# A change to a kernel

A Trainium2 kernel in raw Bass for eight cores. Each change is traced through the code before it is run; then its result is given, and at the end why.

## The inputs

From the reference program:

~~~python
D_MODEL = 2048
BATCH = 4
SEQ = 2048
DEPTH = 1
HEAD_DIM = 128
N_Q_HEADS = 8
N_KV_HEADS = 2
Q_PER_KV = N_Q_HEADS // N_KV_HEADS
ATTN_WIDTH = N_Q_HEADS * HEAD_DIM
KV_WIDTH = N_KV_HEADS * HEAD_DIM
FOURIER_GROUPS = 8
FOURIER_GROUP_DIM = 128
FOURIER_WIDTH = FOURIER_GROUPS * FOURIER_GROUP_DIM
MIX_WIDTH = ATTN_WIDTH + FOURIER_WIDTH
IN_WIDTH = ATTN_WIDTH + 2 * KV_WIDTH + FOURIER_WIDTH
Q_BLOCK = 128
GRID_W = 64
ROPE_THETA = 10000.0
ROPE_PAIRS = HEAD_DIM // 4
D_FF = 5632
CONV_WIDTH = 3
EPS = 1e-6
kernel_name = "hybrid_attn_fourier_convffn_encoder"
def setup_inputs(seed: int = 0) -> dict:
    key = jax.random.key(seed)
    ks = jax.random.split(key, 16)
    f32 = jnp.float32
    def nrm(k, shape, fan_in):
        return jax.random.normal(k, shape, f32) * (fan_in ** -0.5)
    def gain(k, shape):
        return 1.0 + 0.02 * jax.random.normal(k, shape, f32)
    return {
        "x": jax.random.normal(ks[0], (BATCH, SEQ, D_MODEL), f32),
        "norm1_g": gain(ks[1], (DEPTH, D_MODEL)),
        "w_in": nrm(ks[2], (DEPTH, D_MODEL, IN_WIDTH), D_MODEL),
        "q_norm_g": gain(ks[3], (DEPTH, HEAD_DIM)),
        "k_norm_g": gain(ks[4], (DEPTH, HEAD_DIM)),
        "w_fmix": nrm(ks[5], (DEPTH, FOURIER_GROUPS, FOURIER_GROUP_DIM, FOURIER_GROUP_DIM), FOURIER_GROUP_DIM),
        "attn_out_g": gain(ks[6], (DEPTH, ATTN_WIDTH)),
        "fourier_out_g": gain(ks[7], (DEPTH, FOURIER_WIDTH)),
        "w_out": nrm(ks[8], (DEPTH, MIX_WIDTH, D_MODEL), MIX_WIDTH),
        "norm2_g": gain(ks[9], (DEPTH, D_MODEL)),
        "w_up": nrm(ks[10], (DEPTH, D_MODEL, 2 * D_FF), D_MODEL),
        "conv_w": nrm(ks[11], (DEPTH, CONV_WIDTH, 2 * D_FF), CONV_WIDTH),
        "conv_b": 0.01 * jax.random.normal(ks[12], (DEPTH, 2 * D_FF), f32),
        "w_down": nrm(ks[13], (DEPTH, D_FF, D_MODEL), D_FF),
        "final_g": gain(ks[14], (D_MODEL,)),
    }
~~~

## The kernel

This version passes the check below. Parts that the changes do not touch are left out, as marked.

~~~python
import collections
from contextlib import ExitStack
import numpy as np
import ml_dtypes
import concourse.bass as bass
import concourse.mybir as mybir
from concourse.bass_utils import run_bass_kernel_spmd
F32 = mybir.dt.float32
BF16 = mybir.dt.bfloat16
F8 = mybir.dt.float8e4
AF = mybir.ActivationFunctionType
ALU = mybir.AluOpType
AX = mybir.AxisListType
D = 2048
S = 2048
T = 1024
NOWN = T + 2
NF = 257
UT = T + 4
HD = 128
NH = 8
# ... lines 22 to 28 stand in the diff
NST = 4
WK_AT = [0, 1, 2, 4, 6, 8, 10, 12, 14, 16]
WV_AT = [0, 2, 4, 8, 12, 16]
POSTS = [("k", t, 0) for t in range(8)] + [("q", t, 0) for t in range(9)]
for _t in range(8):
    POSTS += [("q", _t, 1), ("k", 8 + _t, 0)]
POSTS.append(("q", 8, 1))
ROPE_ROWS = [t if kind == "k" else (t if t < 8 else 16) for kind, t, _ in POSTS]
RING = [("post", p) for p in range(4, 17)] + [("f", t) for t in range(8)]
RING += [("post", p) for p in range(17, 34)] + [("fold", i) for i in range(16)]
RING_OF = {what: n for n, what in enumerate(RING)}
# ... lines 40 to 66 left out
    at = {p: [] for p in range(NPAIR + LAG)}
# ... lines 68 to 100 left out
FILL_AT, LATER_AT, FILL_USERS, FILL_USER = _fill_plan()
# ... lines 102 to 107 left out
FILL_FREED = []
# ... lines 109 to 122 left out
def fill_freed_dve(what):
    who, value = FILL_FREED[FILL_USER[what]]
# ... lines 125 to 132 left out
PW = [(0, 342), (342, 342), (684, 342)]
W0_TILES = [(4, (2,)), (5, (3,)), (6, (2,)), (0, (2, 3)), (1, (0,)), (2, (1,)), (3, (2,)), (7, (4, 5))]
W0_ADDS = {4: (1,), 5: (2,), 6: (3,), 0: (4, 5), 1: (6,), 2: (7,), 3: (8,), 7: (9, 10)}
N_W0 = 10
W_UNITS = [(dc, wi) for cbk, wi in ((1, 0), (1, 1), (1, 2), (2, 0), (3, 0), (2, 1), (3, 1), (2, 2), (3, 2))
# ... lines 138 to 140 left out
def _wout_plan():
    sums, squares, parts = [], [], []
    waiting, todo = [], []
    for m, (dc, wi) in enumerate(W_UNITS):
        now = []
        if len(waiting) > (1 if dc > 12 else 0):
            now.append(waiting.pop(0))
# ... lines 148 to 152 left out
        else:
            squares.append([])
            waiting.append((dc, wi))
        parts.append(todo[:3])
        del todo[:3]
    assert waiting == [(14, 2), (15, 2)] and not todo
    return sums, squares, parts
W_SUMS, W_SQUARES, W_PARTS = _wout_plan()
SQF_ORDER = [u for us in W_SQUARES for u in us]
SQF_AT = {u: i for i, u in enumerate(SQF_ORDER)}
SQF_RING = {}
for _u in SQF_ORDER:
    if _u[0]:
        SQF_RING[_u] = len(SQF_RING)
U2_VALUE = {(0, k): k + 1 for k in range(16)}
# ... lines 168 to 197 stand in the diff
    if col0 == 512:
        return [(0, 1, 0, 1), (1, 127, 511, -1)]
    return [(0, 128, 1024 - col0, -1)]
def z_first(t):
    return (128 * (t - 4), 1) if t >= 4 else (1 + 128 * (3 - t), 2)
class Mark:
    def __init__(self, sem):
        self.sem = sem
        self.n = 0
    def up(self):
        self.n += 1
        return self.n
def build_program():
    nc = bass.Bass("TRN2", target_bir_lowering=False)
    def dram(name, shape, dt=F32, kind="ExternalInput"):
        return nc.dram_tensor(name, list(shape), dt, kind=kind).ap()
# ... lines 214 to 234 left out
    wup_d = dram("wup", [128, 22 * 8192])
    wdn_d = dram("wdn", [128, 44 * 2048])
# ... lines 237 to 240 left out
    with es:
        arena = es.enter_context(nc.sbuf_tensor("arena", [128, ARENA_BYTES // 4], F32))
        psum = es.enter_context(nc.psum_tensor("psum", [128, 4096], F32))
        def sem(name):
            return es.enter_context(nc.semaphore(name))
        def at(off, nbytes, dtype=F32, shape=None, **dims):
            ap = arena[:, off // 4:(off + nbytes + 3) // 4]
            if dtype != F32:
                ap = ap.bitcast(dtype)
            return ap.rearrange(shape, **dims) if shape else ap
        def ps(bank, n=512, off=0):
            return psum[:, bank * 512 + off:bank * 512 + off + n]
# ... lines 253 to 256 left out
        R_SLOT, R_F, R_Q, R_MIX, R_A, R_C = 0, 49152, 81920, 114944, 147840, 207744
        slots = [at(R_SLOT + i * 16384, 16384, BF16) for i in range(3)]
        slots_kc = [s_.rearrange("p (k c) -> p k c", c=512) for s_ in slots]
        ident = at(R_C, 256, BF16)
        cw = at(R_C + 256, 1056)
        cb = at(R_C + 1312, 352)
# ... lines 263 to 314 left out
        wx = at(R_A, 16384, BF16)
        wx_kc = wx.rearrange("p (k c) -> p k c", c=512)
        hT = at(R_F, 16 * 4104, F32, "p (k t) -> p k t", t=1026)
        fcp = at(R_F + 6 * 4104, 4096)
        sqj = at(R_F + 6 * 4104 + 4096, 2048, BF16)
        acc = at(R_A + 44800, 4104)
        rT = at(R_A + 48904, 4104)
        sqf = [at(R_A + 53008 + i * 1376, 1376) for i in range(2)]
        sqb3 = [at(R_A + 55760 + i * 688, 688, BF16) for i in range(3)]
# ... lines 324 to 334 stand in the diff
        accd = at(R_A + 21504, 2048)
        accdb = at(R_A + 23552, 1024, BF16)
        rd = [at(R_A + 24576 + i * 2048, 2048) for i in range(3)]
        def post_src(p):
            kind, t, _ = POSTS[p]
# ... lines 340 to 345 left out
        def post_col(p):
            kind, t, _ = POSTS[p]
# ... lines 348 to 350 left out
        d_g1, d_gk, d_gq, d_id, d_small = (sem(n_) for n_ in ("d_g1", "d_gk", "d_gq", "d_id", "d_small"))
        d_stg = [sem(f"d_stg{i}") for i in range(4)]
        d_wk = [sem(f"d_wk{i}") for i in range(9)]
        d_wv = [sem(f"d_wv{i}") for i in range(5)]
        d_rope = [sem(f"d_rope{i}") for i in range(4)]
        d_win0, d_win1, d_win3, d_win4 = (sem(f"d_win{i}") for i in (0, 1, 3, 4))
# ... lines 357 to 372 stand in the diff
        s_zD, s_on, s_sqr, s_ssum, s_atm = (sem(n_) for n_ in ("s_zD", "s_on", "s_sqr", "s_ssum", "s_atm"))
        s_ems, s_fn, s_sqh, s_hss, s_hf = (sem(n_) for n_ in ("s_ems", "s_fn", "s_sqh", "s_hss", "s_hf"))
# ... lines 375 to 381 stand in the diff
            w3 = slots_kc[0]
            w2 = slots_kc[1]
            for k in range(16):
                e.wait_ge(s_xcv, k + 1)
                if k in WK_AT:
                    e.wait_ge(d_wk[WK_AT.index(k)], 16)
# ... lines 388 to 395 left out
                e.matmul(ps(7, 1, 8)[0:66, :], xsq[k % 4][:, T:T + 66], onec, start=False, stop=k == 15,
                         skip_group_check=True).then_inc(s_xst, 1)
# ... lines 398 to 403 left out
            for k in range(16):
                if k in WV_AT:
                    e.wait_ge(d_wv[WV_AT.index(k)], 16)
# ... lines 407 to 410 left out
            def ring_tile(n):
# ... lines 412 to 416 left out
                else:
                    before, j = RING[n - 5]
# ... lines 419 to 448 left out
            def tail(j):
                _, rows, heads = post_src(j)
# ... lines 451 to 667 left out
            def first_block(t):
                banks = dict(W0_TILES)[t]
                edge = t in (0, 7)
                c0, n = (1 + t * 128 if t else 0), (129 if edge else 128)
# ... lines 672 to 723 left out
            def norm_sum(dc, wi):
                c0, n = PW[wi]
                b = 6 + wi % 2
                q = 4 * wi + dc - 12
                if dc == 12:
                    e.wait_ge(s_accb, wi + 1)
                    e.matmul(ps(b, n), ones, accb[:, c0:c0 + n], start=True, stop=False)
                e.wait_ge(s_sqb, q + 1)
                e.matmul(ps(b, n), ones, sqb3[q % 3][:, 0:n], start=False, stop=dc == 15).then_inc(s_smm, 1)
            for m_, (dc, wi) in enumerate(W_UNITS):
                c0, n = PW[wi]
                if (dc, wi) == (4, 0):
                    e.wait_ge(d_wx, 16)
                elif (dc, wi) == (8, 0):
                    e.wait_ge(d_wo2, 16)
                elif (dc, wi) == (12, 0):
                    e.wait_ge(d_wo3, 16)
                e.wait_ge(s_wh, (6, 7, 8, 5)[m_] if m_ < 4 else N_W0 + m_ - 3)
                w = wx_kc if dc < 8 else slots_kc[0 if dc < 12 else 1]
                for fc in range(16):
                    m = e.matmul(ps(m_ % 4, n), w[:, fc, (dc % 4) * 128:(dc % 4 + 1) * 128], mixT[:, fc, c0:c0 + n],
                                 start=fc == 0, stop=fc == 15)
# ... lines 746 to 833 stand in the diff
            def last_sum(wv, j):
                if wv == 1:
                    e.wait_ge(s_fb, j + 1)
                    e.matmul(ps(5, 320), ones, sqb[j % 4][:, 0:320], start=j == 0, stop=j == 15).then_inc(s_fm, 1)
# ... lines 838 to 842 left out
            for dc in range(16):
                e.wait_ge(s_fh, 16 + dc - 5)
                last_mms(ps(FIN_RING[(16 + dc) % 6], 320), dc, 512, 320, 0, nch).then_inc(s_fd, 1)
# ... lines 846 to 865 left out
        def _(e):
# ... lines 867 to 896 left out
            def post(p):
                kind, t, _ = POSTS[p]
# ... lines 899 to 962 left out
            def out_norm(i):
# ... lines 964 to 966 left out
                e.activation(junkq, pout, AF.Square, accum_out=stat[:, c:c + 1], saturate=False,
                             scale=RT_1024).then_inc(s_astep, 1)
# ... lines 969 to 1002 left out
            def norm_root(wi):
                c0, n = PW[wi]
                e.wait_ge(s_smm, 4 * wi + 4)
                e.activation(rT[:, c0:c0 + n], ps(6 + wi % 2, n), AF.Ln, bias=epsc, scale=1.0 / D).then_inc(s_astep, 1)
                e.wait_ge(s_astep, step.up())
                e.activation(rT[:, c0:c0 + n], rT[:, c0:c0 + n], AF.Exp, scale=-0.5).then_inc(s_rT, 1)
            e.wait_ge(s_wh, N_W0)
            for m_, (dc, wi) in enumerate(W_UNITS):
# ... lines 1011 to 1013 left out
                for d_, w_ in W_SQUARES[m_]:
                    c0, n = PW[w_]
                    hv = hT[:, d_, c0:c0 + n]
                    if d_ == 0:
                        e.activation(acc[:, c0:c0 + n], hv, AF.Square)
                        continue
                    if d_ > 3:
                        e.wait_ge(s_wh, W_ADD[(d_, w_)])
# ... lines 1022 to 1024 left out
                    e.activation(sqf[i % 2][:, 0:n], hv, AF.Square).then_inc(s_sqf, 1)
                if dc >= 12:
                    c0, n = PW[wi]
                    q = 4 * wi + dc - 12
                    e.wait_ge(s_wh, W_ADD[(dc, wi)])
                    if q >= 3:
# ... lines 1031 to 1051 stand in the diff
                e.activation(rd[wv][:, 0:n], ps(bank, n), AF.Ln, bias=epsc, scale=1.0 / D).then_inc(s_astep, 1)
                e.wait_ge(s_astep, step.up())
                e.activation(rd[wv][:, 0:n], rd[wv][:, 0:n], AF.Exp, scale=-0.5).then_inc(s_rd, 1)
            for dc in range(16):
# ... lines 1056 to 1058 left out
                e.activation(accd if dc == 0 else sqd[dc % 3], hT[:, dc, 1:513], AF.Square).then_inc(s_fq, 1)
            for dc in range(16):
# ... lines 1061 to 1066 left out
                e.activation(sqb[dc % 4][:, 0:320], hT[:, dc, 513:833], AF.Square).then_inc(s_fb, 1)
# ... lines 1068 to 1081 left out
        def _(e):
# ... lines 1083 to 1109 left out
            def post(p):
                bank, rows, heads = post_src(p)
                n = heads * 128
                _, r = post_ss(p)
# ... lines 1114 to 1268 left out
            def first_add(t):
                banks = dict(W0_TILES)[t]
                edge = t in (0, 7)
                c0, n = (1 + t * 128 if t else 0), (129 if edge else 128)
                for i, value in enumerate(W0_ADDS[t]):
                    a, b = (2 * i, 2 * i + 2) if edge else (0, 4)
                    hv = hT[:, a:b, c0:c0 + n]
# ... lines 1276 to 1312 left out
            def norm_part(wi, k):
                c0, n = PW[wi]
                dst, src, r_ = u2T[:, k, c0:c0 + n], hT[:, k, c0:c0 + n], rT[:, c0:c0 + n]
                if wi == 1:
                    dst = u2T[:, k, c0:c0 + 346].rearrange("p (s c) -> p s c", c=173)[:, :, 0:171]
                    src, r_ = src.rearrange("p (s c) -> p s c", c=171), r_.rearrange("p (s c) -> p s c", c=171)
                elif wi == 2:
                    dst = u2T[:, k, c0 + 2:c0 + 2 + n]
# ... lines 1321 to 1325 left out
                if (wi, k) == (1, 15):
                    e.wait_ge(s_u2, U2_VALUE[(1, 15)])
                    for to, at_ in ((513, 515), (514, 512)):
                        e.tensor_scalar(u2T[:, :, to:to + 1], u2T[:, :, at_:at_ + 1], hm[:, 1:2], None,
                                        ALU.mult).then_inc(s_u2, 1)
            e.wait_ge(d_small, 80)
            for m_, (dc, wi) in enumerate(W_UNITS):
                c0, n = PW[wi]
                hv = hT[:, dc, c0:c0 + n]
                if dc == 12:
                    e.wait_ge(s_acc, SQF_RING[(11, wi)] + 1)
                    e.tensor_copy(accb[:, c0:c0 + n], acc[:, c0:c0 + n]).then_inc(s_accb, 1)
                e.wait_ge(s_wu, m_ + 1)
                if wi == 0:
                    e.wait_ge(d_hx[dc], 16)
                e.tensor_tensor(hv, ps(m_ % 4, n), hv, ALU.add).then_inc(s_wh, 1)
                for d_, w_ in W_SQUARES[m_]:
                    if d_ == 0:
                        continue
                    s0, n_ = PW[w_]
                    i = SQF_RING[(d_, w_)]
                    if i:
                        e.wait_ge(s_acc, i)
                    e.wait_ge(s_sqf, i + 1)
                    e.tensor_tensor(acc[:, s0:s0 + n_], acc[:, s0:s0 + n_], sqf[i % 2][:, 0:n_],
# ... lines 1351 to 1381 stand in the diff
                e.tensor_tensor(hv, ps(FIN_RING[m_ % 6], (dc1 - dc0) * n).rearrange("p (d t) -> p d t", t=n), hv,
                                ALU.add).then_inc(s_fh, 1)
            def square_sum(j):
# ... lines 1385 to 1387 left out
                e.tensor_tensor(accd if j < 15 else accdb, accd, sqd[j % 3], ALU.add).then_inc(s_fa, 1)
            def scale_out(dc, wv):
                t0, n = FIN_W[wv]
                hv = hT[:, dc, 1 + t0:1 + t0 + n]
# ... lines 1392 to 1395 left out
                e.scalar_tensor_tensor(hv, hv, gFT[:, dc:dc + 1], rd[wv][:, 0:n], ALU.mult, ALU.mult).then_inc(s_y, 1)
# ... lines 1397 to 1418 left out
        def _(e):
            def weights(dst, src, done):
                e.dma_start(out=dst, in_=src, max_dma_last_dim=8192).then_inc(done, 16)
# ... lines 1422 to 1430 left out
            def table(r):
# ... lines 1432 to 1436 left out
                e.tensor_tensor(ropet[r % 4], ropet[r % 4], gq_bc if POSTS[r][0] == "q" else gk_bc,
                                ALU.mult).then_inc(s_rpm, 1)
# ... lines 1439 to 1446 left out
            weights(slots[2], win_d[:, 8192:2 * 8192], d_win1)
# ... lines 1448 to 1450 left out
            weights(slots[2], win_d[:, 3 * 8192:4 * 8192], d_win3)
            e.dma_start(out=wfb, in_=wf_d).then_inc(d_wf, 16)
            e.wait_ge(s_tile, tile_value(("fold", 15)))
            weights(slots[2], wout_d[:, 0:8192], d_wo0)
            e.wait_ge(s_z, 32)
            weights(wx, wout_d[:, 8192:2 * 8192], d_wx)
# ... lines 1457 to 1483 stand in the diff
            for k in (0, 2):
                e.dma_start(out=stg[k], in_=xo_d[:, k * NOWN:(k + 1) * NOWN]).then_inc(d_stg[k], 16)
            for k in range(4, 16):
                e.wait_ge(s_sq, k - 3)
# ... lines 1488 to 1532 left out
            def result(dc0, dc1, wv):
                t0, n = FIN_W[wv]
# ... lines 1535 to 1555 left out
def _const_tables(half):
    own, mir, oth, halo = _token_order(half)
    slots = np.concatenate([mir, oth])
# ... lines 1559 to 1570 left out
    for par in range(2):
        i = 2 * kk + par
        ang = 2.0 * np.pi * ((jj[:, None] * i[None, :]) % S) / S
        sg = np.where((jj + par) % 2 == 1, 1.0 - 2.0 * half, 1.0)[:, None] * (1.0 - 2.0 * par)
# ... lines 1575 to 1588 left out
    return np.concatenate([cc, ns], axis=1).astype(ml_dtypes.bfloat16)
# ... lines 1590 to 1592 left out
def _tile_rows(w, ncols_blk):
# ... lines 1594 to 1596 left out
    a = w.reshape(nk, 128, nb, ncols_blk).transpose(1, 2, 0, 3)
    return np.ascontiguousarray(a).reshape(128, nb * nk * ncols_blk)
def prep_inputs(x, norm1_g, w_in, q_norm_g, k_norm_g, w_fmix, attn_out_g, fourier_out_g, w_out, norm2_g,
# ... lines 1600 to 1603 left out
    w_out0 = np.asarray(w_out, f32)[0]
    w_up0 = np.asarray(w_up, f32)[0]
    w_dn0 = np.asarray(w_down, f32)[0]
    conv_w0 = np.asarray(conv_w, f32)[0]
# ... lines 1608 to 1623 stand in the diff
    ccs = _channel_dft()
    ident = np.eye(128, dtype=f32).astype(ml_dtypes.bfloat16)
    tabs = [_const_tables(0), _const_tables(1)]
    common = {
        "ccs": ccs, "ident": ident,
        "g1T": np.ascontiguousarray(np.asarray(norm1_g, f32)[0].reshape(16, 128).T),
        "g2T": np.ascontiguousarray(np.asarray(norm2_g, f32)[0].reshape(16, 128).T),
        "gFT": np.ascontiguousarray(np.asarray(final_g, f32).reshape(16, 128).T),
        "gaT": np.ascontiguousarray(np.asarray(attn_out_g, f32)[0].reshape(8, 128).T), "gfT": np.ascontiguousarray(np.asarray(fourier_out_g, f32)[0].reshape(8, 128).T),
        "gq2": _with_swap(q_norm_g), "gk2": _with_swap(k_norm_g),
        "cb": cb_t, "wf": wf_t, "win": win_t, "wout": wout_t, "wup": wup_t, "wdn": wdn_t,
    }
    in_maps = []
    for c in range(8):
        b, half = c // 2, c % 2
# ... lines 1639 to 1654 left out
def kernel(**inputs):
# ... lines 1656 to 1661 left out
    for c in range(8):
        b, half = c // 2, c % 2
# ... lines 1664 to 1666 left out
~~~

## The check

Each version is built for the chip and then run in the instruction-level simulator with its race detector on. The run must end, and the outputs must be finite and agree with the reference within bounds. A version can fail by a data race, a semaphore race, a deadlock, NaN or inf, wrong values, a read of memory that it has not written, or a refusal by the build. The simulator fills memory that was never written with NaN and refuses most reads of bytes that still belong to an earlier tile.

## Change 1, to the kernel above

~~~diff
--- before.py
+++ after.py
@@ -22,7 +22,7 @@
 DFF = 5632
 NCH = DFF // 128
 EPS = 1e-6
-FFB = [(0, 12), (12, 12), (24, 12), (36, 8)]
+BLOCKS = [(0, 4), (4, 8), (12, 8), (20, 8), (28, 8), (36, 8)]
 SCALE = 1.0 / float(np.sqrt(HD))
 RT_HD = 1.0 / float(np.sqrt(HD))
 RT_1024 = 1.0 / float(np.sqrt(1024))
@@ -168,30 +168,47 @@
 U2_VALUE.update({(1, k): 17 + k for k in range(16)})
 U2_VALUE["edges"] = 34
 U2_VALUE.update({(2, k): 35 + k for k in range(16)})
-UD_LOADS = []
-UD_STEPS = []
-for _fb, (_c0, _n) in enumerate(FFB):
-    _first = _c0 // 2 + (1 if _fb else 0)
-    for _b in range(_first, (_c0 + _n) // 2):
-        UD_STEPS.append(("up", _b))
-    if _fb < 3:
-        UD_STEPS.append(("up", (_c0 + _n) // 2))
-    UD_STEPS.append(("down", _fb))
-for _kind, _i in UD_STEPS:
-    UD_LOADS += [("up", _i, 0)] if _kind == "up" else [("down", _i, q) for q in range(4 if _i < 3 else 2)]
-UD_AT = {w: r for r, w in enumerate(UD_LOADS)}
+PRODUCTS = ("m1", "m6", "m7", "m5", "m2", "m3", "m4")
+QUADS = ("11", "12", "21", "22")
+TAPS = [QUADS] + [("22", "11", "12", "21")] * (NCH - 1)
+def product_value(c, name):
+    return QUADS.index(name) + 1 if c == 0 else 4 + 7 * (c - 1) + PRODUCTS.index(name) + 1
+def tap_value(c, quad):
+    return 4 * c + TAPS[c].index(quad) + 1
+def conv_value(c, quad):
+    return 8 * c + 2 * TAPS[c].index(quad) + 2
+def sum_value(c, quad):
+    return 3 * (c - 1) + ("22", "12", "21").index(quad) + 1
+N_DOWN = 32 * (len(BLOCKS) - 1)
+DOWN_PLACES = (0, 2, 4, 5, 3)
+FIRST_PLACES = (2, 3, 4, 5, 5)
+def _down_plan():
+    plan = {c: [] for c in range(NCH)}
+    n = 0
+    for b in range(1, len(BLOCKS)):
+        c0, size = BLOCKS[b]
+        counts = [4] * size if b < len(BLOCKS) - 1 else [5, 5, 5, 5, 5, 5, 2, 0]
+        for i, count in enumerate(counts):
+            for place in sorted((DOWN_PLACES if i else FIRST_PLACES)[:count]):
+                plan[c0 + i].append((place, n))
+                n += 1
+    assert n == N_DOWN
+    return plan
+DOWN_PLAN = _down_plan()
+def down_at(c, place):
+    return [n for p, n in DOWN_PLAN[c] if p == place]
+def down_loads_at(c):
+    return [n // 4 + 1 for _, n in DOWN_PLAN[c] if n % 4 == 0 and 2 <= n // 4 + 1 < N_DOWN // 4]
+def down_col(load):
+    c0, n = BLOCKS[load // 8]
+    return c0 * 2048 + (load % 8) * n * 256
+def last_col(q):
+    return BLOCKS[-1][0] * 2048 + q * BLOCKS[-1][1] * 512
+def act_slot(c):
+    return c % 16
 FIN_W = ((0, 512), (512, 320), (832, 192))
 FIN_RING = (6, 7, 0, 1, 2, 3)
 Y_AFTER = (2, 2, 3, 3, 3, 3, 2, 0)
-def ud_slot(r):
-    return (2 + r) % 3
-def ud_value(r):
-    return 16 * (r // 3 + 1)
-def down_col(fb, q):
-    c0, n = FFB[fb]
-    return (c0 * 4 + q * n) * 512
-def act_slot(c):
-    return c % 16
 def own_map(col0):
     if col0 < 512:
         return [(0, 128, 512 + col0, 1)]
@@ -324,11 +341,28 @@
         accb = at(R_A + 57824, 2052, BF16)
         u2T = at(R_A, 32 * UT, BF16, "p (k t) -> p k t", t=UT)
         actT = at(R_MIX, 32768, BF16, "p (c t) -> p c t", t=1024)
-        tmps = [at(R_A + 32 * UT + i * 4112, 4112) for i in range(2)]
-        sg = at(R_A + 32 * UT + 8224, 4096)
-        tmp3 = [t_[:, 0:1026].rearrange("p (w c) -> p w c", c=342) for t_ in tmps]
-        tmp2 = [t_.rearrange("p (s c) -> p s c", c=514)[:, :, 0:512] for t_ in tmps]
-        sg2 = sg.rearrange("p (s c) -> p s c", c=512)
+        u_a = [[u2T[:, 8 * j:8 * j + 8, 514 * i:514 * i + 514] for j in range(2)] for i in range(2)]
+        t_a = [at(R_A + 32896 + i * 8224, 8224, BF16, "p (k t) -> p k t", t=514) for i in range(3)]
+        S1, S2, S4 = t_a
+        S3 = u_a[1][0]
+        up_w = [at(R_SLOT + 32768 + i * 8192, 8192, BF16, "p (q k c) -> p q k c", q=4, c=128) for i in range(2)]
+        T1, T2, T4 = (at(R_SLOT + i * 2048, 2048, BF16, "p (k c) -> p k c", c=128) for i in range(3))
+        down_w = [at(R_SLOT + 8192 + i * 4096, 4096, BF16, "p (j c) -> p j c", c=256) for i in range(2)]
+        last_w = [at(R_SLOT + off, 8192, BF16, "p (j c) -> p j c", c=512) for off in (8192, 32768, 40960, 0)]
+        gate, value = (at(R_SLOT + 16384 + i * 4096, 4096, F32, "p (h t) -> p h t", h=2) for i in range(2))
+        m1s = [at(R_SLOT + 24576 + i * 2064, 2064, F32, "p (s c) -> p s c", c=258) for i in range(2)]
+        u2s = at(R_SLOT + 28704, 2064, F32, "p (s c) -> p s c", c=258)
+        ws = at(R_A + 57568, 2064, F32, "p (s c) -> p s c", c=258)
+        def group(g):
+            return psum[:, 1024 * g:1024 * g + 1024].rearrange("p (s c) -> p s c", c=512)[:, :, 0:258]
+        def quad_src(c, quad):
+            if c == 0:
+                return group(QUADS.index(quad))
+            return {"11": group(0), "12": m1s[c % 2], "21": u2s, "22": ws}[quad]
+        def quad_dst(quad):
+            return (gate if quad[1] == "1" else value)[:, int(quad[0]) - 1].rearrange("p (s c) -> p s c", c=256)
+        def quad_channel(c, quad):
+            return c if quad[1] == "1" else NCH + c
         sqd = [at(R_A + i * 2048, 2048) for i in range(3)]
         sqb = [at(R_A + 6144 + i * 768, 768, BF16) for i in range(4)]
         hg = at(R_A + 9216, 12288, F32, "p (k t) -> p k t", t=192)
@@ -357,16 +391,18 @@
         d_wf, d_dft, d_ccs, d_rk, d_gain = (sem(n_) for n_ in ("d_wf", "d_dft", "d_ccs", "d_rk", "d_gain"))
         d_wo0, d_wx, d_wo2, d_wo3 = (sem(n_) for n_ in ("d_wo0", "d_wx", "d_wo2", "d_wo3"))
         d_hx = [sem(f"d_hx{i}") for i in range(16)]
-        d_ud = [sem(f"d_ud{i}") for i in range(3)]
+        d_up = [sem(f"d_up{i}") for i in range(2)]
+        d_dn = [sem(f"d_dn{i}") for i in range(2)]
+        d_last = [sem(f"d_last{i}") for i in range(4)]
         d_y = [sem(f"d_y{i}") for i in range(4)]
         s_xst, s_tile, s_trn, s_ab = (sem(n_) for n_ in ("s_xst", "s_tile", "s_trn", "s_ab"))
         s_s, s_pv, s_z, s_om = (sem(n_) for n_ in ("s_s", "s_pv", "s_z", "s_om"))
-        s_w0, s_wu, s_smm, s_up, s_dn = (sem(n_) for n_ in ("s_w0", "s_wu", "s_smm", "s_up", "s_dn"))
+        s_w0, s_wu, s_smm, s_m, s_dn = (sem(n_) for n_ in ("s_w0", "s_wu", "s_smm", "s_m", "s_dn"))
         s_fd, s_fs, s_fm = (sem(n_) for n_ in ("s_fd", "s_fs", "s_fm"))
         s_sq, s_r1, s_fev, s_r, s_tail = (sem(n_) for n_ in ("s_sq", "s_r1", "s_fev", "s_r", "s_tail"))
         s_foc, s_abe, s_exp, s_zA = (sem(n_) for n_ in ("s_foc", "s_abe", "s_exp", "s_zA"))
         s_afin, s_eroot, s_fnm, s_hroot = (sem(n_) for n_ in ("s_afin", "s_eroot", "s_fnm", "s_hroot"))
-        s_sqf, s_sqb, s_rT, s_ct, s_sg = (sem(n_) for n_ in ("s_sqf", "s_sqb", "s_rT", "s_ct", "s_sg"))
+        s_sqf, s_sqb, s_rT, s_m1, s_ct, s_sg = (sem(n_) for n_ in ("s_sqf", "s_sqb", "s_rT", "s_m1", "s_ct", "s_sg"))
         s_fq, s_fb, s_rd, s_astep = (sem(n_) for n_ in ("s_fq", "s_fb", "s_rd", "s_astep"))
         s_const, s_xcv, s_v1, s_fevD = (sem(n_) for n_ in ("s_const", "s_xcv", "s_v1", "s_fevD"))
         s_qn, s_rot, s_qr, s_fo, s_fold = (sem(n_) for n_ in ("s_qn", "s_rot", "s_qr", "s_fo", "s_fold"))
@@ -375,7 +411,8 @@
         s_wh, s_acc, s_accb, s_u2 = (sem(n_) for n_ in ("s_wh", "s_acc", "s_accb", "s_u2"))
         s_cv, s_act, s_dh, s_fh, s_fa, s_y, s_vstep = (sem(n_) for n_ in ("s_cv", "s_act", "s_dh", "s_fh", "s_fa",
                                                                          "s_y", "s_vstep"))
-        s_rpm = sem("s_rpm")
+        s_ts, s_u2s, s_ws, s_quad, s_tv = (sem(n_) for n_ in ("s_ts", "s_u2s", "s_ws", "s_quad", "s_tv"))
+        s_rpm, s_tp = sem("s_rpm"), sem("s_tp")
         block = es.enter_context(nc.Block())
         @block.tensor
         def _(e):
@@ -746,88 +783,113 @@
                 m.then_inc(s_wu, 1)
                 for unit in W_SUMS[m_]:
                     norm_sum(*unit)
-            def up_sweep(c, gv, wi):
-                c0 = 342 * wi
-                w = slots[ud_slot(UD_AT[("up", c // 2, 0)])].rearrange("p (k j c) -> p k j c", j=4, c=128)
+            def first_quad(quad, half):
+                i, j = int(quad[0]) - 1, int(quad[1]) - 1
+                c0 = 514 * i + 256 * half
                 for k in range(16):
-                    if c == 0:
-                        if (wi, gv) == (0, 0):
-                            if k == 9:
-                                norm_sum(14, 2)
-                                norm_sum(15, 2)
-                            if k == 0 or k > 8:
-                                e.wait_ge(s_u2, U2_VALUE[(1, max(k, 8))])
-                        elif (wi, gv, k) == (1, 0, 0):
-                            e.wait_ge(s_u2, U2_VALUE["edges"])
-                        elif (wi, gv) == (2, 0):
-                            e.wait_ge(s_u2, U2_VALUE[(2, k)])
-                    m = e.matmul(ps(3 * gv + wi, 344), w[:, k, 2 * (c % 2) + gv, :], u2T[:, k, c0:c0 + 344],
-                                 start=k == 0, stop=k == 15)
-                if wi == 2:
-                    m.then_inc(s_up, 1)
-            def up_block(b):
-                r = UD_AT[("up", b, 0)]
-                e.wait_ge(d_ud[ud_slot(r)], ud_value(r))
-                for c in (2 * b, 2 * b + 1):
-                    if c == 0:
-                        e.wait_ge(s_wh, N_W0 + len(W_UNITS) - 3)
-                        for wi in range(3):
-                            for gv in range(2):
-                                if (wi, gv) == (0, 1):
-                                    e.wait_ge(s_wh, N_W0 + len(W_UNITS))
-                                up_sweep(c, gv, wi)
-                        continue
-                    for gv in range(2):
-                        e.wait_ge(s_cv, 4 * (c - 1) + 2 * gv + 2)
-                        for wi in range(3):
-                            up_sweep(c, gv, wi)
-            def down_block(fb):
-                cbase, nch = FFB[fb]
-                e.wait_ge(s_act, cbase + nch)
-                for q in range(4):
-                    r = UD_AT[("down", fb, q)]
-                    w = slots[ud_slot(r)][:, 0:nch * 512].rearrange("p (j c) -> p j c", c=512)
-                    e.wait_ge(d_ud[ud_slot(r)], ud_value(r))
-                    for i in range(8):
-                        n = 32 * fb + 8 * q + i
-                        if n >= 2:
-                            e.wait_ge(s_dh, n - 1)
-                        t0 = 512 * (i % 2)
-                        for j in range(nch):
-                            m = e.matmul(ps(6 + n % 2), w[:, j, (i // 2) * 128:(i // 2 + 1) * 128],
-                                         actT[:, act_slot(cbase + j), t0:t0 + 512], start=j == 0, stop=j == nch - 1)
-                        m.then_inc(s_dn, 1)
-            for kind, i in UD_STEPS:
-                if kind == "up":
-                    up_block(i)
-                elif i < 3:
-                    down_block(i)
-            cbase, nch = FFB[3]
-            def last_w(dc):
-                r = UD_AT[("down", 3, dc // 8)]
-                w4 = slots[ud_slot(r)].rearrange("p (q j c) -> p q j c", q=2, c=512)
-                return w4[:, (dc // 4) % 2]
+                    if (quad, half) == ("11", 0):
+                        if k == 0:
+                            e.wait_ge(s_u2, U2_VALUE[(0, 15)])
+                        if k == 9:
+                            norm_sum(14, 2)
+                            norm_sum(15, 2)
+                    elif (quad, half) == ("21", 0):
+                        e.wait_ge(s_u2, U2_VALUE[(2, k)])
+                    m = e.matmul(group(QUADS.index(quad))[:, half, :], up_w[0][:, 2 * (k // 8) + j, k % 8, :],
+                                 u2T[:, k, c0:c0 + 258], start=k == 0, stop=k == 15)
+                if half == 1:
+                    m.then_inc(s_m, 1)
+            e.wait_ge(d_up[0], 16)
+            e.wait_ge(s_wh, N_W0 + len(W_UNITS))
+            first_quad("11", 0)
+            first_quad("12", 0)
+            e.wait_ge(s_u2, U2_VALUE["edges"])
+            first_quad("11", 1)
+            first_quad("12", 1)
+            first_quad("21", 0)
+            first_quad("22", 0)
+            first_quad("21", 1)
+            first_quad("22", 1)
+            def product(g, tokens, weights, first, last):
+                for k in range(8):
+                    for h in range(2):
+                        m = e.matmul(group(g)[:, h, :], weights[:, k, :], tokens[:, k, 256 * h:256 * h + 258],
+                                     start=first and k == 0, stop=last and k == 7, skip_group_check=True)
+                m.then_inc(s_m, 1)
+            def down_tile(n):
+                load = n // 4
+                cbase, nch = BLOCKS[n // 32]
+                if n % 4 == 0:
+                    e.wait_ge(d_dn[load % 2], 16 * (load // 2 + 1))
+                if n % 32 == 0:
+                    e.wait_ge(s_act, 2 * (cbase + nch))
+                if n >= 2:
+                    e.wait_ge(s_dh, n - 1)
+                w = down_w[load % 2]
+                c0, t0 = 128 * (n // 2 % 2), 512 * (n % 2)
+                for j in range(nch):
+                    m = e.matmul(ps(6 + n % 2), w[:, j, c0:c0 + 128], actT[:, act_slot(cbase + j), t0:t0 + 512],
+                                 start=j == 0, stop=j == nch - 1)
+                m.then_inc(s_dn, 1)
+            for c in range(1, NCH):
+                w = up_w[c % 2]
+                e.wait_ge(d_up[c % 2], 16 * (c // 2 + 1))
+                e.wait_ge(s_cv, conv_value(c - 1, "11"))
+                product(0, u_a[0][0], w[:, 0], True, False)
+                for n in down_at(c, 0):
+                    down_tile(n)
+                if c == 1:
+                    e.wait_ge(s_ts, 2)
+                    e.wait_ge(s_cv, conv_value(0, "12"))
+                else:
+                    e.wait_ge(s_quad, sum_value(c - 1, "12"))
+                e.wait_ge(s_tv, 2 * c)
+                product(1, S2, T2, True, False)
+                if c == 1:
+                    e.wait_ge(s_ts, 3)
+                    e.wait_ge(s_cv, conv_value(0, "21"))
+                else:
+                    e.wait_ge(s_quad, sum_value(c - 1, "21"))
+                e.wait_ge(s_tp, 2 * c - 1)
+                product(2, S3, w[:, 1], True, False)
+                for n in down_at(c, 2):
+                    down_tile(n)
+                e.wait_ge(s_u2s, c)
+                product(1, S1, T1, False, False)
+                for n in down_at(c, 3):
+                    down_tile(n)
+                e.wait_ge(s_m1, c)
+                product(0, u_a[0][1], w[:, 2], False, True)
+                for n in down_at(c, 4):
+                    down_tile(n)
+                if c == 1:
+                    e.wait_ge(s_ts, 4)
+                e.wait_ge(s_quad, sum_value(c, "22"))
+                product(1, S4, w[:, 3], False, True)
+                for n in down_at(c, 5):
+                    down_tile(n)
+                e.wait_ge(s_ws, c)
+                e.wait_ge(s_tp, 2 * c)
+                product(2, u_a[1][1], T4, False, True)
+            cbase, nch = BLOCKS[-1]
             def last_mms(out, dc, t0, n, j0, j1):
-                w3_ = last_w(dc)
                 for j in range(j0, j1):
-                    m = e.matmul(out, w3_[:, j, (dc % 4) * 128:(dc % 4 + 1) * 128],
+                    m = e.matmul(out, last_w[dc // 4][:, j, (dc % 4) * 128:(dc % 4 + 1) * 128],
                                  actT[:, act_slot(cbase + j), t0:t0 + n], start=j == 0, stop=j == nch - 1)
                 return m
-            r = UD_AT[("down", 3, 0)]
-            e.wait_ge(d_ud[ud_slot(r)], ud_value(r))
-            e.wait_ge(s_dh, 96)
-            e.wait_ge(s_act, NCH - 1)
+            e.wait_ge(d_last[0], 16)
+            e.wait_ge(s_dh, N_DOWN)
+            e.wait_ge(s_act, 2 * (NCH - 1))
             for dc in range(4):
                 if dc == 2:
-                    e.wait_ge(s_cv, 4 * (NCH - 1) + 2)
+                    e.wait_ge(s_cv, conv_value(NCH - 1, "11"))
                 last_mms(ps(FIN_RING[dc]), dc, 0, 512, 0, nch - 1)
-            e.wait_ge(s_act, NCH)
+            e.wait_ge(s_act, 2 * NCH)
             for dc in range(4):
                 last_mms(ps(FIN_RING[dc]), dc, 0, 512, nch - 1, nch).then_inc(s_fd, 1)
             for dc in range(4, 16):
-                if dc == 8:
-                    r = UD_AT[("down", 3, 1)]
-                    e.wait_ge(d_ud[ud_slot(r)], ud_value(r))
+                if dc % 4 == 0:
+                    e.wait_ge(d_last[dc // 4], 16)
                 if dc >= 6:
                     e.wait_ge(s_fh, dc - 5)
                 last_mms(ps(FIN_RING[dc % 6]), dc, 0, 512, 0, nch).then_inc(s_fd, 1)
@@ -1031,21 +1093,42 @@
                         e.wait_ge(s_smm, q - 2)
                     e.activation(sqb3[q % 3][:, 0:n], hT[:, dc, c0:c0 + n], AF.Square).then_inc(s_sqb, 1)
             norm_root(2)
+            def tap(c, quad):
+                ch = quad_channel(c, quad)
+                if c:
+                    e.wait_ge(s_act, 2 * (c - 1) + int(quad[0]))
+                e.activation(quad_dst(quad), quad_src(c, quad)[:, :, 1:257], AF.Identity, bias=cb[:, ch:ch + 1],
+                             scale=cw[:, 3 * ch + 1:3 * ch + 2]).then_inc(s_ct, 1)
+            def silu(c, quad):
+                e.wait_ge(s_cv, conv_value(c, quad))
+                e.activation(quad_dst(quad), quad_dst(quad), AF.Silu).then_inc(s_sg, 1)
             e.wait_ge(d_small, 80)
-            for c in range(NCH):
-                for gv in range(2):
-                    ch = gv * NCH + c
-                    e.wait_ge(s_up, 2 * c + gv + 1)
-                    if c:
-                        if gv:
-                            e.wait_ge(s_act, c)
-                        else:
-                            e.wait_ge(s_sg, c)
-                    pf3 = psum[:, 1536 * gv:1536 * gv + 1536].rearrange("p (w c) -> p w c", c=512)
-                    e.activation(tmp3[gv], pf3[:, :, 1:343], AF.Identity, bias=cb[:, ch:ch + 1],
-                                 scale=cw[:, 3 * ch + 1:3 * ch + 2]).then_inc(s_ct, 1)
-                e.wait_ge(s_cv, 4 * c + 2)
-                e.activation(sg2, tmp2[0], AF.Silu).then_inc(s_sg, 1)
+            for quad in QUADS:
+                e.wait_ge(s_m, product_value(0, quad))
+                tap(0, quad)
+            silu(0, "11")
+            silu(0, "21")
+            for c in range(1, NCH):
+                if c > 1:
+                    silu(c - 1, "11")
+                    e.wait_ge(s_quad, sum_value(c - 1, "21"))
+                    tap(c - 1, "21")
+                e.wait_ge(s_m, product_value(c, "m1"))
+                if c > 2:
+                    e.wait_ge(s_cv, conv_value(c - 2, "12"))
+                e.activation(m1s[c % 2], group(0), AF.Copy).then_inc(s_m1, 1)
+                if c > 1:
+                    silu(c - 1, "21")
+                e.wait_ge(s_quad, sum_value(c, "22"))
+                tap(c, "22")
+                e.wait_ge(s_m, product_value(c, "m2"))
+                tap(c, "11")
+                e.wait_ge(s_quad, sum_value(c, "12"))
+                tap(c, "12")
+            silu(NCH - 1, "11")
+            e.wait_ge(s_quad, sum_value(NCH - 1, "21"))
+            tap(NCH - 1, "21")
+            silu(NCH - 1, "21")
             e.activation(dmy[0:1, 1:2], onec[0:1], AF.Exp)
             def final_root(wv, bank):
                 n = FIN_W[wv][1]
@@ -1351,31 +1434,86 @@
                                     ALU.add).then_inc(s_acc, 1)
                 for part in W_PARTS[m_]:
                     norm_part(*part)
+            def weight_sums(c):
+                w = up_w[c % 2]
+                e.wait_ge(d_up[c % 2], 16 * (c // 2 + 1))
+                if c > 1:
+                    e.wait_ge(s_m, product_value(c - 1, "m5"))
+                e.tensor_tensor(T1, w[:, 1], w[:, 0], ALU.subtract).then_inc(s_tv, 1)
+                e.wait_ge(s_tv, 2 * c - 1)
+                if c > 1:
+                    e.wait_ge(s_tp, 2 * (c - 1))
+                e.tensor_tensor(T2, w[:, 3], T1, ALU.subtract).then_inc(s_tv, 1)
+            weight_sums(1)
             for k in range(16):
                 norm_part(2, k)
-            def conv(c):
-                for gv in range(2):
-                    ch = gv * NCH + c
-                    pf3 = psum[:, 1536 * gv:1536 * gv + 1536].rearrange("p (w c) -> p w c", c=512)
-                    e.wait_ge(s_ct, 2 * c + gv + 1)
-                    e.scalar_tensor_tensor(tmp3[gv], pf3[:, :, 0:342], cw[:, 3 * ch:3 * ch + 1], tmp3[gv], ALU.mult,
-                                           ALU.add).then_inc(s_cv, 1)
-                    e.wait_ge(s_cv, 4 * c + 2 * gv + 1)
-                    e.scalar_tensor_tensor(tmp3[gv], pf3[:, :, 2:344], cw[:, 3 * ch + 2:3 * ch + 3], tmp3[gv], ALU.mult,
-                                           ALU.add).then_inc(s_cv, 1)
-                e.wait_ge(s_cv, 4 * c + 4)
-                e.wait_ge(s_sg, c + 1)
-                e.tensor_tensor(actT[:, act_slot(c), :].rearrange("p (s c) -> p s c", c=512), tmp2[1], sg2,
+            def conv(c, quad):
+                ch = quad_channel(c, quad)
+                src, dst = quad_src(c, quad), quad_dst(quad)
+                e.wait_ge(s_ct, tap_value(c, quad))
+                e.scalar_tensor_tensor(dst, src[:, :, 0:256], cw[:, 3 * ch:3 * ch + 1], dst, ALU.mult,
+                                       ALU.add).then_inc(s_cv, 1)
+                e.wait_ge(s_cv, conv_value(c, quad) - 1)
+                e.scalar_tensor_tensor(dst, src[:, :, 2:258], cw[:, 3 * ch + 2:3 * ch + 3], dst, ALU.mult,
+                                       ALU.add).then_inc(s_cv, 1)
+            def gated(c, i):
+                e.wait_ge(s_cv, conv_value(c, f"{i + 1}2"))
+                e.wait_ge(s_sg, 2 * c + i + 1)
+                e.tensor_tensor(actT[:, act_slot(c), 512 * i:512 * i + 512], value[:, i], gate[:, i],
                                 ALU.mult).then_inc(s_act, 1)
-            for kind, i in UD_STEPS:
-                if kind == "up":
-                    conv(2 * i)
-                    conv(2 * i + 1)
-                elif i < 3:
-                    for n in range(32 * i, 32 * i + 32):
-                        hv = hT[:, (n // 2) % 16, 1 + 512 * (n % 2):513 + 512 * (n % 2)]
-                        e.wait_ge(s_dn, n + 1)
-                        e.tensor_tensor(hv, ps(6 + n % 2), hv, ALU.add).then_inc(s_dh, 1)
+            def down_adds(c, place):
+                for n in down_at(c, place):
+                    hv = hT[:, (n // 2) % 16, 1 + 512 * (n % 2):513 + 512 * (n % 2)]
+                    e.wait_ge(s_dn, n + 1)
+                    e.tensor_tensor(hv, ps(6 + n % 2), hv, ALU.add).then_inc(s_dh, 1)
+            e.wait_ge(s_u2, U2_VALUE[(2, 15)])
+            e.tensor_tensor(S1, u_a[1][0], u_a[1][1], ALU.add).then_inc(s_ts, 1)
+            e.wait_ge(s_ts, 1)
+            e.tensor_tensor(S2, S1, u_a[0][0], ALU.subtract).then_inc(s_ts, 1)
+            conv(0, "11")
+            conv(0, "12")
+            gated(0, 0)
+            e.wait_ge(s_m, product_value(0, "21"))
+            e.tensor_tensor(S3, u_a[0][0], u_a[1][0], ALU.subtract).then_inc(s_ts, 1)
+            conv(0, "21")
+            conv(0, "22")
+            e.tensor_tensor(S4, u_a[0][1], S2, ALU.subtract).then_inc(s_ts, 1)
+            for c in range(1, NCH):
+                if c > 1:
+                    e.wait_ge(s_m, product_value(c - 1, "m4"))
+                    e.tensor_tensor(u2s, group(2), u2s, ALU.add).then_inc(s_quad, 1)
+                    conv(c - 1, "12")
+                    gated(c - 1, 0)
+                    down_adds(c - 1, 5)
+                    conv(c - 1, "21")
+                down_adds(c, 0)
+                e.wait_ge(s_m, product_value(c, "m6"))
+                e.wait_ge(s_m1, c)
+                if c > 1:
+                    e.wait_ge(s_cv, conv_value(c - 1, "21"))
+                e.tensor_tensor(u2s, group(1), m1s[c % 2], ALU.add).then_inc(s_u2s, 1)
+                gated(c - 1, 1)
+                e.wait_ge(s_m, product_value(c, "m7"))
+                e.tensor_tensor(ws, group(2), m1s[c % 2], ALU.add).then_inc(s_ws, 1)
+                down_adds(c, 2)
+                e.wait_ge(s_m, product_value(c, "m5"))
+                e.wait_ge(s_ws, c)
+                e.tensor_tensor(ws, group(1), ws, ALU.add).then_inc(s_quad, 1)
+                down_adds(c, 3)
+                conv(c, "22")
+                conv(c, "11")
+                down_adds(c, 4)
+                e.wait_ge(s_m, product_value(c, "m3"))
+                e.tensor_tensor(m1s[c % 2], group(1), m1s[c % 2], ALU.add).then_inc(s_quad, 1)
+                if c + 1 < NCH:
+                    weight_sums(c + 1)
+            c = NCH - 1
+            e.wait_ge(s_m, product_value(c, "m4"))
+            e.tensor_tensor(u2s, group(2), u2s, ALU.add).then_inc(s_quad, 1)
+            conv(c, "12")
+            gated(c, 0)
+            conv(c, "21")
+            gated(c, 1)
             def last_add(m_, dc0, dc1, t0, n):
                 hv = hT[:, dc0:dc1, 1 + t0:1 + t0 + n]
                 e.wait_ge(s_fd, m_ + 1)
@@ -1457,27 +1595,52 @@
             e.wait_ge(s_om, 4)
             weights(slots[0], wout_d[:, 2 * 8192:3 * 8192], d_wo2)
             weights(slots[1], wout_d[:, 3 * 8192:4 * 8192], d_wo3)
-            for r, (kind, i, q) in enumerate(UD_LOADS):
-                dst = slots[ud_slot(r)]
-                if r == 0:
-                    e.wait_ge(s_w0, N_W0)
-                elif r == 1:
-                    e.wait_ge(s_wu, W_UNITS.index((11, 2)) + 1)
-                elif r == 2:
-                    e.wait_ge(s_wu, len(W_UNITS))
+            def up_load(c):
+                weights(up_w[c % 2].rearrange("p q k c -> p (q k c)"), wup_d[:, c * 4096:(c + 1) * 4096], d_up[c % 2])
+            def down_load(load):
+                n = BLOCKS[load // 8][1] * 256
+                weights(down_w[load % 2].rearrange("p j c -> p (j c)")[:, 0:n],
+                        wdn_d[:, down_col(load):down_col(load) + n], d_dn[load % 2])
+            def last_load(q):
+                weights(last_w[q].rearrange("p j c -> p (j c)"), wdn_d[:, last_col(q):last_col(q) + 4096], d_last[q])
+            def third_sum(c):
+                e.wait_ge(s_tv, 2 * c - 1)
+                e.tensor_tensor(up_w[c % 2][:, 1], up_w[c % 2][:, 3], up_w[c % 2][:, 1],
+                                ALU.subtract).then_inc(s_tp, 1)
+            def fourth_sum(c):
+                e.wait_ge(s_tv, 2 * c)
+                if c > 1:
+                    e.wait_ge(s_m, product_value(c - 1, "m4"))
+                e.tensor_tensor(T4, up_w[c % 2][:, 2], T2, ALU.subtract).then_inc(s_tp, 1)
+            e.wait_ge(s_w0, N_W0)
+            up_load(0)
+            up_load(1)
+            e.wait_ge(s_wu, W_UNITS.index((11, 2)) + 1)
+            down_load(0)
+            down_load(1)
+            third_sum(1)
+            fourth_sum(1)
+            e.wait_ge(s_m, product_value(0, "22"))
+            up_load(2)
+            for c in range(1, NCH):
+                for load in down_loads_at(c):
+                    e.wait_ge(s_dn, 4 * (load - 1))
+                    down_load(load)
+                if c + 1 < NCH:
+                    third_sum(c + 1)
+                if c + 2 == NCH:
+                    e.wait_ge(s_dn, N_DOWN)
+                    last_load(0)
+                e.wait_ge(s_m, product_value(c, "m3"))
+                e.wait_ge(s_tp, 2 * c)
+                if c + 2 < NCH:
+                    up_load(c + 2)
                 else:
-                    before, b, q_ = UD_LOADS[r - 3]
-                    if before == "up":
-                        e.wait_ge(s_up, 4 * b + 4)
-                    else:
-                        e.wait_ge(s_dn, 32 * b + 8 * q_ + 8)
-                if kind == "up":
-                    weights(dst, wup_d[:, i * 8192:(i + 1) * 8192], d_ud[ud_slot(r)])
-                elif i < 3:
-                    n = FFB[i][1] * 512
-                    weights(dst[:, 0:n], wdn_d[:, down_col(i, q):down_col(i, q) + n], d_ud[ud_slot(r)])
-                else:
-                    weights(dst, wdn_d[:, down_col(3, 2 * q):down_col(3, 2 * q) + 8192], d_ud[ud_slot(r)])
+                    last_load(c + 3 - NCH)
+                if c + 1 < NCH:
+                    fourth_sum(c + 1)
+            e.wait_ge(s_m, product_value(NCH - 1, "m4"))
+            last_load(3)
         @block.sync
         def _(e):
             e.dma_start(out=g1T, in_=g1_d).then_inc(d_g1, 16)
@@ -1608,16 +1771,15 @@
     conv_b0 = np.asarray(conv_b, f32)[0]
     win_t = _tile_rows(w_in0, 512)
     wout_t = _tile_rows(w_out0, 512)
-    g = w_up0[:, :DFF].reshape(16, 128, NCH, 128)
-    v = w_up0[:, DFF:].reshape(16, 128, NCH, 128)
-    gv = np.stack([g, v], axis=3)
-    gv = gv.reshape(16, 128, 22, 2, 2, 128)
-    wup_t = np.ascontiguousarray(gv.transpose(1, 2, 0, 3, 4, 5)).reshape(128, 22 * 8192)
+    g = w_up0[:, :DFF].reshape(2, 8, 128, NCH, 128)
+    v = w_up0[:, DFF:].reshape(2, 8, 128, NCH, 128)
+    gv = np.stack([g, v], axis=1)
+    wup_t = np.ascontiguousarray(gv.transpose(3, 4, 0, 1, 2, 5)).reshape(128, NCH * 4096)
     parts = []
-    wd = w_dn0.reshape(NCH, 128, 4, 512)
-    for (cbase, nch) in FFB:
-        for q in range(4):
-            parts.append(np.ascontiguousarray(wd[cbase:cbase + nch, :, q, :].transpose(1, 0, 2)).reshape(128, nch * 512))
+    for n, (cbase, nch) in enumerate(BLOCKS):
+        size = 512 if n == len(BLOCKS) - 1 else 256
+        wd = w_dn0[cbase * 128:(cbase + nch) * 128].reshape(nch, 128, D // size, size)
+        parts.append(np.ascontiguousarray(wd.transpose(1, 2, 0, 3)).reshape(128, nch * D))
     wdn_t = np.concatenate(parts, axis=1)
     wf_t = np.ascontiguousarray(np.asarray(w_fmix, f32)[0].transpose(1, 0, 2)).reshape(128, 1024)
     cb_t = np.ascontiguousarray(conv_b0.reshape(88, 128).T)
~~~

### Trace

**Step 1. Hunks in order.**
- `FFB` becomes `BLOCKS`. The `UD_*` tables become `PRODUCTS`, `QUADS`, `TAPS`, value functions, `_down_plan` and its helpers.
- SBUF views: `tmps`, `sg` go; `S1`..`S4`, `up_w`, `T1`,`T2`,`T4`, `down_w`, `last_w`, `gate`, `value`, `m1s`, `u2s`, `ws` come. `group(g)` is PSUM banks 2g, 2g+1.
- Semaphores: `d_ud`, `s_up` go; `d_up`, `d_dn`, `d_last`, `s_m`, `s_m1`, `s_ts`, `s_u2s`, `s_ws`, `s_quad`, `s_tv`, `s_tp` come.
- Tensor: chunk 0 is four direct quadrants, later chunks seven products, with down tiles between.
- Scalar: taps, silu, copy of m1. Vector: sums, convs, gating. GpSimd: loads, `third_sum`, `fourth_sum`.
- Host: layouts of `wup`, `wdn`.

**Step 2. Bytes.** Slot 0: T at 0..6144, `down_w` at 8192..16384. Slot 1: `gate`, `value` 16384..24576, `m1s` to 28704, `u2s` to 30768. Slot 2: `up_w` 32768..49152. In R_A, `u2T` takes 32896, three `t_a` end at 57568, `ws` ends at 59632; the region is 207744 − 147840 = 59904. It fits.

Who still uses these bytes? S2 (41120..49344) lies on `acc` and the head of `rT`; S4 (49344..57568) on `rT`, `sqf`, `sqb3`; `ws` on the tail of `sqb3` and on `accb`. S1 and S2 come after `e.wait_ge(s_u2, U2_VALUE[(2, 15)])`, so every reader of `rT` is done. S4 follows `conv(0, "22")`, hence `s_ct` 4, `s_m` 4, and the last `norm_sum` on the tensor queue. Other tenants of R_A+32896 are in left-out lines.

Slot 0 is loaded after the (11,2) unit; T1 is written after vector has waited all `s_wu`. Slot 1 is first written after `s_m` 1, behind every output unit.

**Step 3. Algebra.** The host array is (p, c, khalf, gate/value, k8, n), so q = 0..3 is B11, B12, B21, B22; `first_quad` indexes `2 * (k // 8) + j`, which agrees. S1=A21+A22, S2=S1−A11, S3=A11−A21, S4=A12−S2. T1=B12−B11, T2=B22−T1, third B22−B12, T4=B21−T2.
- Group 0: m1+m2 = C11.
- `ws` = m7+m1, then +(m6+m5) = C22.
- `m1s` += m6+m5+m3 = C12.
- `u2s` = m6+m1, then += m7+m4 = C21, the negated T4 making this an addition.

All four match the Winograd form. The operands round to bf16, which raises error, but no factor is lost. Bounds are not printed.

**Step 4. Chunk 0 on tensor.** Columns 0..257 wait `s_u2` 16; 256..513 wait the edges, 34; 514..771 wait (2,k), through 50. The last window ends at 514+256+258 = 1028. "22" uses banks 6 and 7; by then `norm_root(2)` has read bank 6, since `s_u2` 50 needs its `rT`.

Suspicion: S3 overwrites `u_a[1][0]` after `product_value(0, "21")` = 3, while "22" half 1 still reads that view for k below 8. Does anything wait for `s_m` 4? Vector runs `gated(0, 0)` first, which waits `s_sg` 1. Scalar increments that in `silu(0, "11")`, issued after the loop `for quad in QUADS` waited `s_m` 4. So `s_sg` 1 follows the whole of "22"; `gated(0, 0)` closes it.

S4 reads S2 with no wait on `s_ts` 2. Between them vector waits `s_cv` on its own later convs, and the Trainium skill's PSUM page states that the VectorE queue is strict FIFO. The kernel also relies on it where `acc` gets an unsignalled Square followed by a signalled one. A completed later conv therefore covers S2.

**Step 5. Counters, c = 1, 20, 43.** Tensor issues m1,m6,m7,m5,m2,m3,m4: for c=1 `s_m` 5..11, for c=20 138..144, for c=43 299..305, as `product_value` says. Convs run 22, 11, 12, 21, the last two in the next trip; taps match. `s_quad` runs 22, 12, 21. `s_act` is 2c+1, 2c+2. `s_tp` is third 2c−1, fourth 2c. All agree.

**Step 6. PSUM hand-overs.** m2 waits `s_m1`, the copy out of group 0. m5 waits `s_u2s`. m3 waits sum "22", m4 waits `s_ws`. The next trip's m1, m6, m7 wait conv "11", sums "12" and "21". The PSUM page allows a synchronised read within an accumulation group; `product` starts m6 with `first` True and adds m5, m3 with False, so the bits stay set. Two `h` halves lie in separate banks, so their starts do not clear each other. No two engines share a bank at one time.

**Step 7. SBUF reuse.** `u2s` waits conv (c−1,"21"), whose count also covers conv (c−1,"22") on `ws`. `m1s[c % 2]` waits conv (c−2,"12"). Taps wait `s_act` for their row. T1 waits m5 of c−1, T2 also `s_tp` 2(c−1), T4 waits m4. `up_load(c + 2)` waits m3 and `s_tp` 2c: product reads, `third_sum` and the read of `w[:,2]` are all finished.

**Step 8. Down plan.** Per block 8×4 = 32; last 5×6+2 = 32; total 160. Tile 0 falls at c=4 place 2 and waits `s_act` 8, which is `gated(3, 1)`, done before vector waits m7's sum. So no cycle. At c=36 two tiles share place 5: the second needs the add at place 4, which precedes vector's m3 wait. Place 0 at c=37 needs a place-5 add, after m4(36) already issued.

Loads: n=4 triggers load 2 after `s_dn` 4; n=152 triggers load 39. Two buffers, wait 16·(load//2+1). Slot reuse in `actT`: chunk 4 is consumed by c=19, overwritten by chunk 20 after `down_adds(19, 5)`.

**Step 9. Queue cycle on GpSimd.** Trip c waits tiles of c, then `s_tv` 2c+1 (vector's end of trip c), m3, then m4. Tensor's trip c needs only `s_tp` 2c−1 and 2c, issued in trip c−1, and vector needs the load issued in trip c−1. No cycle appears.

**Step 10. Tail.** At c=42 `s_dn` 160, then `last_load(0)` on `down_w`; loads 1 and 2 replace `up_w[0]`, `up_w[1]`; load 3 waits m4(43) before covering T. Column starts 36·2048 + q·4096 match the host's 512-wide parts. Banks 0 and 1 wait conv "11"; banks 2 and 3 follow `s_act` 88, after sum "12".

**Step 11. Operands.** The GpSimd subtractions use SBUF only. Each vector sum has one PSUM input, and every output there is SBUF. All start at partition 0. The final consumers of `nch` and `last_mms` in left-out lines cannot be checked.

**Step 12. Weighing.** No fault was found. The riskiest new access is S3 in place over A21, closed by `gated(0, 0)` through `s_sg`. The remaining doubts are bf16 error of the sums against unseen bounds, and left-out lines. The forecast is that the version will pass.

Verdict before the run: it passes the check (chance of passing: 77 in 100).

### Result

The version passed the check. It also gave the right result on a Trainium2 chip.

## Why change 1 passed

A near version failed with a data race:

~~~text
RaceCondition: Single-core race (core 0)
WRITE(arena) without proper synchronization with prior op READ(arena) which is Pool instruction #67, but this WRITE is only synchronized with Pool instructions through #66.
Prior Instruction I-17572 :  PL TensorTensor out=[dt.bfloat16@arena_set+2048:[[106240, 128], [1, 1024]]] in=[dt.bfloat16@arena_set+22528:[[106240, 128], [1, 1024]], dt.bfloat16@arena_set+1024:[[106240, 128], [1, 1024]]] op=AluOpType.subtract  update:S[s_tp]++1
[cut]
~~~

From that version to this one:

~~~diff
--- before.py
+++ after.py
@@ -182,4 +182,5 @@
 N_DOWN = 32 * (len(BLOCKS) - 1)
 DOWN_PLACES = (0, 2, 4, 5, 3)
+FIRST_PLACES = (2, 3, 4, 5, 5)
 def _down_plan():
     plan = {c: [] for c in range(NCH)}
@@ -189,5 +190,5 @@
         counts = [4] * size if b < len(BLOCKS) - 1 else [5, 5, 5, 5, 5, 5, 2, 0]
         for i, count in enumerate(counts):
-            for place in sorted(DOWN_PLACES[:count]):
+            for place in sorted((DOWN_PLACES if i else FIRST_PLACES)[:count]):
                 plan[c0 + i].append((place, n))
                 n += 1
@@ -1441,4 +1442,6 @@
                 e.tensor_tensor(T1, w[:, 1], w[:, 0], ALU.subtract).then_inc(s_tv, 1)
                 e.wait_ge(s_tv, 2 * c - 1)
+                if c > 1:
+                    e.wait_ge(s_tp, 2 * (c - 1))
                 e.tensor_tensor(T2, w[:, 3], T1, ALU.subtract).then_inc(s_tv, 1)
             weight_sums(1)
@@ -1487,4 +1490,6 @@
                 e.wait_ge(s_m, product_value(c, "m6"))
                 e.wait_ge(s_m1, c)
+                if c > 1:
+                    e.wait_ge(s_cv, conv_value(c - 1, "21"))
                 e.tensor_tensor(u2s, group(1), m1s[c % 2], ALU.add).then_inc(s_u2s, 1)
                 gated(c - 1, 1)
@@ -1624,16 +1629,15 @@
                 if c + 1 < NCH:
                     third_sum(c + 1)
-                if c + 2 < NCH:
-                    e.wait_ge(s_m, product_value(c, "m3"))
-                    up_load(c + 2)
-                elif c + 2 == NCH:
+                if c + 2 == NCH:
                     e.wait_ge(s_dn, N_DOWN)
                     last_load(0)
-                    e.wait_ge(s_m, product_value(c, "m3"))
-                    last_load(1)
+                e.wait_ge(s_m, product_value(c, "m3"))
+                e.wait_ge(s_tp, 2 * c)
+                if c + 2 < NCH:
+                    up_load(c + 2)
+                else:
+                    last_load(c + 3 - NCH)
                 if c + 1 < NCH:
                     fourth_sum(c + 1)
-            e.wait_ge(s_m, product_value(NCH - 1, "m3"))
-            last_load(2)
             e.wait_ge(s_m, product_value(NCH - 1, "m4"))
             last_load(3)
~~~

The place most easily broken is the rewriting of `T2` and `up_w` while Pool's `fourth_sum` still reads them. The near version's message names only the prior reader: it writes offset 2048 (`T4`) and reads 22528 and 1024. In bf16 elements these are byte 45056, `up_w[1][:, 2]`, and byte 2048, `T2`. So it is `fourth_sum(c)` for an odd c.

The cut message does not name the writer. In the printed lines, the next writes of those bytes that could be unordered are the `T2` write in `weight_sums(c + 1)` and the load `up_load(c + 2)` (`last_load(2)` for c = 43). In the near version neither had a wait ordering it after that read. Both follow m3, and tensor had by then waited only `s_tp` 2c-1, at m7, which proves `third_sum`. The wait for 2c comes later, before m4. That agrees with "only synchronized with Pool instructions through #66".

Here `e.wait_ge(s_tp, 2 * (c - 1))` precedes the `T2` write, and `e.wait_ge(s_tp, 2 * c)` precedes the load (for c = 42 and 43, `last_load`). Both candidates are thus ordered.

The rule is that a write must wait for an earlier read on another engine to complete. The message enforces it, and the Trainium skill's big-picture page says that engines synchronize only through semaphores.

The trace in hindsight. The forecast was right. Step 7 closes the near version's printed race: `s_tp` 2(c-1) for T2 and 2c for the load.

Step 9, "needs only `s_tp` 2c−1 and 2c, issued in trip c−1", is false. Tile 132 at c=36 needs load 33, and tile 152 at c=40 needs load 38, each issued in Pool's same trip. Those loads wait `s_dn` 128 and 148, already reachable, so no cycle arises. The same step's "Trip c waits tiles of c" is also inexact: for c = 5 to 35 the load's `s_dn` wait counts only tiles through trip c−1.

Step 4's example of `acc` is not on the vector queue: that Square is a ScalarE instruction. The same page calls that queue strict FIFO too, so the conclusion about S2 stands.

Step 11, "Each vector sum has one PSUM input", is false: S1 to S4, T1 and T2 have none.

The simulator pass settles bf16 error for this check, and step 2's other tenants and step 11's unseen consumers for the run. The chip gave the right result, as separately reported.

To carry over. When engines share scratch operands or weight slots, list every reader of the bytes, helper engines included, and check that each rewrite comes, by its own wait or through other engines' waits, after that reader's own last count, not only after an earlier increment of the same semaphore.
